# A change to a kernel

A Trainium2 kernel in raw Bass. Each change is traced through the code before it is run; then its result is given, and at the end why.

## The inputs

From the reference program:

~~~python
D_MODEL = 2048
BATCH = 1
SEQ = 256
DEPTH = 2
GRID_W = 64
N_MEM = 256
EPS = 1e-6
RW_HEADS = 16
RW_HEAD = 64
RW_WIDTH = RW_HEADS * RW_HEAD
W_LORA = 64
A_LORA = 64
V_LORA = 32
G_LORA = 160
RW_GN_EPS = 64e-5
AT_HEADS = 16
AT_KV_HEADS = 4
AT_HEAD = 64
AT_Q = AT_HEADS * AT_HEAD
AT_KV = AT_KV_HEADS * AT_HEAD
Q_BLOCK = 128
ROPE_THETA = 10000.0
X_HEADS = 4
X_HEAD = 128
X_WIDTH = X_HEADS * X_HEAD
D_FF = -(-8 * D_MODEL // (3 * 256)) * 256
RW_COLS = 3 * RW_WIDTH + 2 * W_LORA + 2 * A_LORA + G_LORA
AT_COLS = AT_Q + 2 * AT_KV
GATE_COLS = 2 * D_MODEL
IN_COLS = RW_COLS + AT_COLS + GATE_COLS
kernel_name = "bidir_rwkv7_axial_gqa_hybrid"
~~~

The reference program's inputs, by name, type and shape:

~~~text
x: float32 [1, 256, 2048]
mem: float32 [1, 256, 2048]
n_mix_pre: float32 [2, 2048]
n_mix_post: float32 [2, 2048]
n_x_pre: float32 [2, 2048]
n_x_post: float32 [2, 2048]
n_ffn_pre: float32 [2, 2048]
n_ffn_post: float32 [2, 2048]
n_mem: float32 [2, 2048]
w_in: float32 [2, 2048, 9120]
rw_mu_prev: float32 [2, 3488]
rw_mu_next: float32 [2, 3488]
rw_w0: float32 [2, 2, 1024]
rw_w_up: float32 [2, 2, 64, 1024]
rw_a0: float32 [2, 2, 1024]
rw_a_up: float32 [2, 2, 64, 1024]
rw_g_up: float32 [2, 160, 1024]
rw_v0: float32 [1, 1024]
rw_v_down: float32 [1, 1024, 32]
rw_v_up: float32 [1, 32, 1024]
rw_k_k: float32 [2, 1024]
rw_k_a: float32 [2, 1024]
rw_r_k: float32 [2, 16, 64]
rw_ln_w: float32 [2, 1024]
rw_ln_b: float32 [2, 1024]
w_rw_out: float32 [2, 1024, 2048]
at_q_norm: float32 [2, 64]
at_k_norm: float32 [2, 64]
w_at_out: float32 [2, 1024, 2048]
w_o: float32 [2, 2048, 2048]
x_wq: float32 [2, 2048, 512]
x_wkv: float32 [2, 2048, 1024]
x_wo: float32 [2, 512, 2048]
ffn_wg: float32 [2, 2048, 5632]
ffn_wu: float32 [2, 2048, 5632]
ffn_wd: float32 [2, 5632, 2048]
~~~

## The kernel

This version passes the check below. Parts that the changes do not touch are left out, as marked.

~~~python
from contextlib import ExitStack, contextmanager
import numpy as np
import concourse.bass as bass
from concourse import mybir
F32 = mybir.dt.float32
F32R = mybir.dt.float32r
ALU = mybir.AluOpType
ACT = mybir.ActivationFunctionType
AX_X = mybir.AxisListType.X
P = 128
D_MODEL, SEQ, DEPTH, N_MEM = 2048, 256, 2, 256
GRID_W = 64
EPS = 1e-6
# ... lines 14 to 23 left out
D_FF = -(-8 * D_MODEL // (3 * 256)) * 256
# ... lines 25 to 28 left out
TOK = SEQ // P
KD = D_MODEL // P
UNIT = 512
RING = 8
AHEAD = 6
# ... lines 34 to 61 left out
def shape_constants():
# ... lines 63 to 89 left out
    tok = np.arange(SEQ)
    pos = np.stack([tok // GRID_W, tok % GRID_W]).astype(np.float32)
# ... lines 92 to 94 left out
    put("carry", np.broadcast_to((tok % CHUNK != 0).astype(np.float32), (P, SEQ)))
    return out
class Tally:
    def __init__(self, sem, scale=1):
        self.sem, self.count, self.loop, self.scale = sem, 0, None, scale
    def at(self, back=0):
        n = (self.count - back) * self.scale
        return n if self.loop is None else self.loop[0] * (self.loop[1] * self.scale) + n
    def next(self, n=1):
        self.count += n
        return self.at()
# ... lines 106 to 116 left out
def repeat(eng, times, per):
    start = {t: t.count for t in per}
    with eng.Fori(0, times) as i:
        for t, n in per.items():
            t.loop = (i, n)
        yield i
        for t, n in per.items():
            assert t.count - start[t] == n, (t.sem, t.count - start[t], n)
    for t, n in per.items():
        t.loop = None
        t.count = start[t] + times * n
def encoder_kernel(nc, a, out):
    with ExitStack() as ctx:
        def sb(name, shape):
            return ctx.enter_context(nc.sbuf_tensor("sb_" + name, shape, F32))
        def sem(name):
            return ctx.enter_context(nc.semaphore(name))
        with ExitStack() as places:
            ring_parts, opT_parts, arena_parts, streams_parts, y_at_parts = (
                places.enter_context(nc.sbuf_tensor(f"sb_{name}_parts", shape, F32R))
                for name, shape in (("ring", [P, RING, UNIT]), ("opT", [P, KD, SEQ]), ("arena", [P, 14336]),
                                    ("streams", [P, 5, D_MODEL]), ("y_at", [P, PAIRS, SEQ])))
        ring = sb("ring", [P, RING, UNIT])
        opT = sb("opT", [P, KD, SEQ])
        arena = sb("arena", [P, 14336])
        streams = sb("streams", [P, 5, D_MODEL])
        y_at = sb("y_at", [P, PAIRS, SEQ])
        x = streams[:, 1:5:2, :]
        tok_buf = sb("tok_buf", [P, TOK, D_MODEL])
        rows = sb("rows", [P, 2, TOK, UNIT])
# ... lines 147 to 151 left out
        memv = sb("memv", [P, TOK, X_WIDTH])
        const = sb("const", [P, N_CONST])
        cols = sb("cols", [P, DEPTH, N_COLS])
        cols_mix = sb("cols_mix", [P, DEPTH, 28])
        cols_ka = sb("cols_ka", [P, DEPTH, PAIRS])
        vdown = sb("vdown", [P, PAIRS, V_LORA])
        stat = sb("stat", [P, 64])
# ... lines 159 to 170 left out
        v_at = view(3584, TOK, AT_KV)
# ... lines 172 to 191 left out
        tb = tok_buf[:, :, :].rearrange("p a b -> p (a b)")
# ... lines 193 to 224 left out
        prow = view(0, DEPTH, 2, P)
        junk = view(0, D_MODEL)
        gain_row = view(2048, D_MODEL)
# ... lines 228 to 246 left out
        psum = ctx.enter_context(nc.psum_tensor("psum", [P, 8, 512], F32))
        gates = streams[:, 1:5, :].rearrange("p (t b) d -> p t (b d)", t=TOK).rearrange("p t (u n) -> p u t n", n=UNIT)
        acc = psum[:, 0:4, :].rearrange("p (u t) n -> p u t n", t=TOK)
        work = psum[:, 4:8, :]
        gate_acc = psum[:, 6:8, :]
        x_saved = nc.dram_tensor("x_saved", [P, TOK, D_MODEL], F32, kind="Internal").ap()
# ... lines 253 to 265 left out
        s_mem = sem("mem_landed")
        s_mem_free = sem("tok_buf_free_for_mem")
        s_gain = sem("gain_row_landed")
# ... lines 269 to 275 left out
        s_operand = sem("operand_split")
        s_asked = sem("branch_weights_asked_for")
        s_emptied = sem("unit_emptied")
        s_branch = sem("branch_unit_emptied")
        s_gate = sem("gate_unit_emptied")
        s_x_idle = sem("x_idle_from_vector")
        s_x_saved = sem("x_saved_in_dram")
        s_x_back = sem("x_back_in_place")
        s_rows_free = sem("unit_rows_transposed")
        s_full = sem("work_bank_full")
        s_drained = sem("work_bank_drained")
        s_sfull = sem("scan_bank_full")
        s_sdrained = [sem(f"scan_bank{b}_drained") for b in range(SCAN_BANKS)]
        s_pool = sem("pool_result")
        s_for_pool = sem("vector_result_for_pool")
# ... lines 291 to 296 stand in the diff
        s_for_act = sem("vector_result_for_scalar")
        s_from_act = sem("scalar_result_for_vector")
        s_out = sem("output_stored")
        w_in = a["w_in"]
        C_LORA, C_Q = 3 * RW_WIDTH, RW_COLS
        C_KV, C_G = RW_COLS + AT_Q, RW_COLS + AT_COLS
        def slabs_of(w2d, ncols):
            return w2d.rearrange("(s p) (u n) -> u s p n", p=P, n=ncols)
        rows_landed = Tally(s_rows, 16)
        block = ctx.enter_context(nc.Block())
        @block.sync
        def _(sp):
            slab = Tally(s_used)
            sp.dma_start(const[:, :], a["shape_constants"]).then_inc(s_const, 16)
            sp.dma_start(x, a["x"].rearrange("b (t p) d -> p (b t) d", p=P)).then_inc(s_x, 16)
# ... lines 312 to 323 left out
            for l in range(DEPTH):
                mem_w = slabs_of(a["x_wkv"][l], UNIT)
# ... lines 326 to 328 left out
                rkv = slabs_of(w_in[l][:, 0:3 * RW_WIDTH], UNIT)
                with repeat(sp, 3, {slab: 32}) as i:
# ... lines 331 to 334 left out
                lora = slabs_of(w_in[l][:, C_LORA:C_LORA + UNIT], UNIT)
                for s in range(16):
                    load(whole(lora[0, s]))
                qkv = slabs_of(w_in[l][:, C_Q:C_Q + AT_COLS], UNIT)
# ... lines 339 to 341 left out
                gate_w = slabs_of(w_in[l][:, C_G:C_G + 2 * D_MODEL], UNIT)
                wr, wa = slabs_of(a["w_rw_out"][l], UNIT), slabs_of(a["w_at_out"][l], UNIT)
                with repeat(sp, PAIRS, {slab: 16}) as i:
                    for s in range(16):
                        load(whole(gate_w[i, s]))
                with repeat(sp, 4, {slab: 16}) as i:
# ... lines 348 to 351 left out
                wo = slabs_of(a["w_o"][l], UNIT)
                with repeat(sp, 4, {slab: 16}) as i:
                    for s in range(16):
                        load(whole(wo[i, s]))
                xq = slabs_of(a["x_wq"][l], UNIT)
                for s in range(16):
                    load(whole(xq[0, s]))
                xo = slabs_of(a["x_wo"][l], UNIT)
                for u in range(4):
                    for s in range(4):
                        load(whole(xo[u, s]))
                wg, wu = slabs_of(a["ffn_wg"][l], 256), slabs_of(a["ffn_wu"][l], 256)
                t0 = 0
                for tiles in FF_PARTS:
# ... lines 366 to 368 left out
                    with repeat(sp, n // 2, {slab: 32}) as i:
# ... lines 370 to 372 left out
                    wd = slabs_of(a["ffn_wd"][l][t0 * P:(t0 + tiles) * P, :], UNIT)
                    wd_v = wd.rearrange("(i j) s p n -> j i s p n", j=2)
                    with repeat(sp, 2, {slab: 2 * tiles}) as i:
# ... lines 376 to 383 left out
        def _(pool):
            pool.wait_ge(s_rows_zero, 1)
            for l in range(DEPTH):
# ... lines 387 to 422 left out
            landed = Tally(s_lw, 16)
            for_pool = Tally(s_for_pool)
            gain = Tally(s_gain_free)
            for l in range(DEPTH):
                pool.wait_ge(s_mem_free, l + 1)
                pool.dma_start(tok_buf[:, :, :], a["mem"].rearrange("b (t p) d -> p (b t) d", p=P)).then_inc(s_mem, 16)
# ... lines 429 to 432 left out
                with repeat(pool, PAIRS, {landed: n_lw, for_pool: 1}) as i:
# ... lines 434 to 449 left out
                    for d in range(2):
                        for n in (32, 64):
                            in_n = cst(f"in{n}").rearrange("p (h n) -> p h n", h=2).unsqueeze(1).to_broadcast([P, NCH, 2, HEAD])
                            ins = nc.gpsimd.tensor_tensor(OFF[n][:, d].rearrange("p c (h n) -> p c h n", h=2),
                                                          A_c[:, d].unsqueeze(2).to_broadcast([P, NCH, 2, HEAD]), in_n, ALU.mult)
                    ins.then_inc(s_pool, 1)
                for name in ("n_mix_post", "n_x_post", "n_ffn_post"):
                    if name == "n_x_post":
# ... lines 458 to 460 left out
                        pool.dma_start(x, x_saved if l else a["x"].rearrange("b (t p) d -> p (b t) d", p=P)).then_inc(s_x_back, 16)
                    pool.wait_ge(s_gain_free, gain.next())
                    pool.dma_start(gain_row, a[name][l].partition_broadcast(P)).then_inc(s_gain, 16)
        @block.tensor
        def _(pe):
            slab = Tally(s_used)
            split = Tally(s_split)
            ready = Tally(s_operand)
            emptied = Tally(s_emptied)
            branch = Tally(s_branch)
            branch.next(2)
            gate = Tally(s_gate)
            gate.next()
            full = Tally(s_full)
            for_pe = Tally(s_for_pe)
            lw = Tally(s_lw, 16)
            scan = Banks(Tally(s_sfull), s_sdrained)
            scan_before, scan_last, scan_start = None, [None], [0]
            from_act = Tally(s_act_pe)
            exps = Tally(s_exps)
            from_pool = Tally(s_pool)
            def unit(ub, nslab, operand, width=UNIT, wait=True, between=None):
                if wait:
                    if emptied.count >= 2:
                        pe.wait_ge(s_emptied, emptied.at(1))
                    emptied.next()
                for k in range(nslab):
                    slot = slab.count % RING
                    slab.next()
                    pe.wait_ge(s_split, split.next())
                    high, low = operand(k)
                    w_high, w_low = ring_high[:, slot, 0:width], ring_parts[:, slot, 0:width]
                    for tok in range(TOK):
                        c = slice(tok * P, (tok + 1) * P)
                        nc.tensor.matmul(acc[:, ub, tok, 0:width], high[:, c], w_high, start=k == 0, stop=False)
                        nc.tensor.matmul(acc[:, ub, tok, 0:width], high[:, c], w_low, start=False, stop=False)
                        last = nc.tensor.matmul(acc[:, ub, tok, 0:width], low[:, c], w_high, start=False, stop=k == nslab - 1)
                    last.then_inc(s_used, 1)
                    if between and k == nslab // 2 - 1:
                        between()
            def gate_unit():
                pe.wait_ge(s_gate, gate.at())
                gate.next()
                for k in range(KD):
# ... lines 505 to 507 left out
                    for tok in range(TOK):
                        last = nc.tensor.matmul(gate_acc[:, tok, :], opT[:, k, tok * P:(tok + 1) * P], ring[:, slot, :],
                                                start=k == 0, stop=k == KD - 1)
                        if tok == TOK - 1:
                            last.then_inc(s_used, 1)
                        yield
            def settle():
                if emptied.count:
                    pe.wait_ge(s_emptied, emptied.at())
# ... lines 517 to 527 left out
            def transpose_unit(ub, tiles, lag, aligned=False):
                pe.wait_ge(s_emptied, emptied.at(lag))
                for b0 in range(0, len(tiles), 2):
                    def go(bank):
                        for j, w in enumerate(tiles[b0:b0 + 2]):
                            for tok in range(TOK):
                                c0 = (b0 + j) * P
                                last = nc.tensor.transpose(bank[0:w, j * SEQ + tok * P:j * SEQ + (tok + 1) * P],
                                                           rows[:, ub, tok, c0:c0 + w], ident)
                        return last
                    fill(go, aligned and b0 + 2 >= len(tiles))
            def transpose_tok(n_src=TOK):
                for tok in range(TOK):
                    pe.wait_ge(s_for_pe, for_pe.next())
                    for g in range(KD // 4):
                        def go(bank):
                            for j in range(4):
                                k = 4 * g + j
                                last = nc.tensor.transpose(bank[:, j * P:(j + 1) * P], tok_buf[:, tok, k * P:(k + 1) * P], ident)
# ... lines 547 to 577 left out
            for l in range(DEPTH):
# ... lines 579 to 581 left out
            for l in range(DEPTH):
# ... lines 583 to 587 left out
                with repeat(pe, 3, {slab: 32, split: 32, emptied: 2, full: 4}):
# ... lines 589 to 596 left out
                with repeat(pe, 5, {full: 4, for_pe: 2}):
# ... lines 598 to 601 left out
                def scores(g):
                    if g:
                        pe.wait_ge(s_exps, exps.next())
                    for tile in range(2):
                        for h in range(2):
                            r = slice(h * HEAD, (h + 1) * HEAD)
# ... lines 608 to 630 left out
                if l:
                    pe.wait_ge(s_for_pe, for_pe.next())
                    def low(bank):
                        for j in range(PAIRS):
                            last = nc.tensor.matmul(bank[0:V_LORA, 0:SEQ], vdown[:, j, :], v_all[:, j, :],
                                                    start=j == 0, stop=j == PAIRS - 1)
                        return last
                    fill(low, aligned=True)
                pe.wait_ge(s_for_pe, for_pe.next())
                settle()
                with repeat(pe, PAIRS, {scan.tally: PER_PAIR, for_pe: 4, from_act: 2, from_pool: 1, slab: 16, gate: 1, lw: 7 if l else 6}):
# ... lines 642 to 665 left out
                    pe.wait_ge(s_act_pe, from_act.next())
# ... lines 667 to 681 left out
                    pe.wait_ge(s_act_pe, from_act.next())
# ... lines 683 to 772 left out
                    step(KD * TOK)
# ... lines 774 to 782 left out
                with repeat(pe, 4, {slab: 16, split: 16, branch: 2}):
# ... lines 784 to 790 left out
                with repeat(pe, 2, {slab: 32, split: 32, emptied: 2}):
# ... lines 792 to 820 left out
                for tiles in FF_PARTS:
                    settle()
                    for half in range(0, tiles, 8):
                        with repeat(pe, min(8, tiles - half) // 4, {slab: 32, split: 32, emptied: 2, full: 4}):
# ... lines 825 to 828 left out
                    with repeat(pe, 2, {slab: 2 * tiles, split: 2 * tiles, emptied: 2}):
# ... lines 830 to 832 left out
        def _(act):
            slab = Tally(s_used)
            to_split = Tally(None)
            for_act = Tally(s_for_act)
            rows_free = Tally(s_rows_free)
            def high(n):
                for _ in range(n):
# ... lines 840 to 842 left out
                    nc.scalar.activation(ring_high[:, slot, :], ring[:, slot, :], ACT.Copy).then_inc(s_high, 1)
                    to_split.next()
            def operand_high():
                for tok in range(TOK):
                    c = slice(tok * P, (tok + 1) * P)
                    act.wait_ge(s_for_act, for_act.next())
                    nc.scalar.activation(op_high[:, :, c], opT[:, :, c], ACT.Copy).then_inc(s_from_act, 1)
                    from_act.next()
            def unit_rows(ub, nslab, width=UNIT, turned=True, split=None):
                high(nslab if split is None else split)
# ... lines 853 to 856 left out
                act.wait_ge(s_used, slab.next(nslab))
                nc.scalar.activation(rows[:, ub, :, 0:width], acc[:, ub, :, 0:width], ACT.Copy).then_inc(s_emptied, 1)
            def skip(n):
                scan.tally.next(n)
            def sbank(shared=False):
                b, free = scan.now()
                act_bank[0] = b
                if shared:
                    act.wait_ge(s_sdrained[b], free + 1)
                    scan.tally.next()
                else:
                    act.wait_ge(s_sfull, scan.tally.next())
                return psum[:, b, :]
            def sdrain(ins, n=2):
                ins.then_inc(s_sdrained[act_bank[0]], n)
            def turned_pairs(dst, bank):
                src = bank[:, 0:2 * P].rearrange("p (c n) -> p c n", c=2)
                for h in range(2):
                    for odd in range(2):
# ... lines 876 to 889 stand in the diff
                from_act.next()
            def exps(scale, banks, prob):
                act.wait_ge(s_for_act, for_act.next())
                for k in range(8):
                    last = nc.scalar.activation(prob[:, k, :], banks[:, k // 2, (k % 2) * SEQ:(k % 2 + 1) * SEQ], ACT.Exp,
# ... lines 895 to 900 stand in the diff
            for l in range(DEPTH):
                act.wait_ge(s_mem, 16 * (l + 1))
                if l == 0:
                    act.wait_ge(s_x, 16)
                act.wait_ge(s_for_act, for_act.next())
                if l == 0:
                    high(AHEAD)
                rms(tok_buf)
                operand_high()
                unit_rows(0, 16)
                unit_rows(1, 16, turned=False)
                act.wait_ge(s_for_act, for_act.next())
                rms(x)
                operand_high()
                with repeat(act, 3, {slab: 32, to_split: 32, rows_free: 2}):
# ... lines 916 to 920 left out
                unit_rows(1, 16, split=16 - AHEAD)
                with repeat(act, 5, {for_act: 1, from_act: 1}):
                    root(rt_tmp)
                for g in range(AT_KV_HEADS):
                    exps(HEAD ** -0.5, psum[:, 0:4, :], probs[g % 2]).then_inc(s_exps, 1)
                act.wait_ge(s_for_act, for_act.next())
                for d in range(2):
                    r = slice(d * 64, (d + 1) * 64)
                    nc.scalar.activation(lora_in[r, 0, d, :], low_in[r, 0, :], ACT.Tanh)
                nc.scalar.activation(lora_in[:, 2, 0, :], low_in[:, 2, :], ACT.Sigmoid)
                nc.scalar.activation(lora_in[0:32, 2, 1, :], low_in[0:32, 3, :], ACT.Sigmoid).then_inc(s_from_act, 1)
                from_act.next()
                if l:
                    act.wait_ge(s_x_saved, 16 * l)
                with repeat(act, PAIRS, {scan.tally: PER_PAIR, for_act: 5, from_act: 3, slab: 16}) as i:
                    start = scan.tally.count
                    act.wait_ge(s_for_act, for_act.next())
                    if l:
                        nc.scalar.activation(tmp2[:, :], tmp2[:, :], ACT.Sigmoid)
                    nc.scalar.activation(sig, sig, ACT.Sigmoid).then_inc(s_from_act, 1)
                    from_act.next()
                    skip(3 if l else 2)
                    bank = sbank()
                    sdrain(nc.scalar.activation(g_cur[:, :], bank[:, 0:SEQ], ACT.Copy))
# ... lines 945 to 947 left out
                    act.wait_ge(s_for_act, for_act.next())
                    nc.scalar.activation(p_inc, inc, ACT.Exp, scale=-DECAY)
                    nc.scalar.activation(p_inv, inc, ACT.Exp, scale=DECAY)
                    nc.scalar.activation(p_exc, exc, ACT.Exp, scale=-DECAY).then_inc(s_from_act, 1)
                    from_act.next()
                    v_bank = sbank()
                    turned_pairs(Vc[:, :, :].rearrange("p (c k) n -> p c k n", k=2), v_bank)
                    act.wait_ge(s_for_act, for_act.next())
                    for buf, which, src in ((KB, 0, b_side), (KB, 1, E_c), (AR, 0, ar_side[:, 1]), (AR, 1, ar_side[:, 0])):
                        for h in range(2):
                            r = slice(h * HEAD, (h + 1) * HEAD)
                            ins = nc.scalar.activation(buf[r, :, :, which, r], src[r], ACT.Copy)
# ... lines 960 to 962 left out
                    for d in range(2):
                        for c2 in range(0, NCH, 2):
                            bank = sbank()
                            sdrain(nc.scalar.activation(KBt[:, d, c2:c2 + 2].rearrange("p c w n -> p (c w n)"), bank, ACT.Copy))
                    for d in range(2):
                        bank = sbank(shared=True)
                        sdrain(nc.scalar.activation(X2_c[:, :, d], bank.rearrange("p (x c n) -> p x c n", x=2, c=NCH), ACT.Copy), 1)
                    for d in range(2):
                        bank = sbank(shared=True)
                        sdrain(nc.scalar.activation(X_c[:, d].rearrange("p c n -> p (c n)"), bank[:, 256:512], ACT.Copy), 1)
                        skip(1)
                    skip(4)
                    for n in (32, 64):
                        for d in range(2):
                            skip(1)
                            bank = sbank()
                            sdrain(nc.scalar.activation(ET[:, d].rearrange("p c n -> p (c n)"), bank, ACT.Copy))
                        skip(2)
                    for n in range(NCH):
                        bank = sbank()
                        sdrain(nc.scalar.activation(Wc[:, :, :].rearrange("p d n -> p (d n)"), bank[:, 0:P], ACT.Copy))
                        skip(3 if n < NCH - 1 else 2)
                    root(stat[:, 8:12])
                    bank = sbank()
                    turned_pairs(tmp[:, :].rearrange("p (c k n) -> p c k n", k=2, n=CHUNK), bank)
                    skip(PER_PAIR - (scan.tally.count - start))
                    act.wait_ge(s_used, slab.next(16))
                    act.wait_ge(s_for_act, for_act.next())
                    nc.scalar.activation(gates[:, i], gate_acc, ACT.Sigmoid).then_inc(s_gate, 1)
                nc.scalar.activation(op_high[:, 0:PAIRS, :], y_rw, ACT.Copy)
                nc.scalar.activation(op_high[:, PAIRS:2 * PAIRS, :], y_at[:, :, :], ACT.Copy).then_inc(s_from_act, 1)
                from_act.next()
                to_split.next(PAIRS * 16)
                high(AHEAD)
                with repeat(act, 4, {slab: 16, to_split: 16}):
                    high(16)
                    slab.next(16)
                def product(n, nslab, ubs):
# ... lines 1001 to 1013 stand in the diff
                from_act.next()
                act.wait_ge(s_for_act, for_act.next())
                nc.scalar.activation(op_high[:, 0:X_HEADS, :], x_y, ACT.Copy).then_inc(s_from_act, 1)
# ... lines 1017 to 1026 stand in the diff
                        with repeat(act, min(8, tiles - half) // 4, {slab: 32, to_split: 32, rows_free: 2, from_act: 2}):
                            for ub in (1, 0):
                                high(16)
                                act.wait_ge(s_rows_free, rows_free.at(1))
                                rows_free.next()
                                act.wait_ge(s_used, slab.next(16))
                                nc.scalar.activation(rows[:, ub, :, 0:256], acc[:, ub, :, 0:256], ACT.Silu).then_inc(s_from_act, 1)
                                from_act.next()
                    if l == DEPTH - 1 and part == len(FF_PARTS) - 1:
                        high(4 * tiles - AHEAD)
                    else:
                        with repeat(act, 2, {to_split: 2 * tiles}):
                            high(2 * tiles)
# ... lines 1040 to 1045 stand in the diff
            slab = Tally(s_used)
            split = Tally(s_high)
            full = Tally(s_full)
            drained = Tally(s_drained)
            step = Tally(s_dve)
            for_pe = Tally(s_for_pe)
            for_act = Tally(s_for_act)
# ... lines 1053 to 1058 stand in the diff
            dve.sem_inc(s_branch, 2)
            branch.next(2)
            dve_bank = [0]
            for b in range(SCAN_BANKS):
                dve.sem_inc(s_sdrained[b], 2)
            def own(ins):
                ins.then_inc(s_dve, 1)
                dve.wait_ge(s_dve, step.next())
            def to_pe(ins):
                ins.then_inc(s_for_pe, 1)
                for_pe.next()
            def to_act(ins):
                ins.then_inc(s_for_act, 1)
                for_act.next()
            def act_result():
                dve.wait_ge(s_from_act, from_act.next())
# ... lines 1075 to 1092 left out
            def sdrain(ins, n=2, wait=False):
                b = dve_bank[0]
                ins.then_inc(s_sdrained[b], n)
                if wait:
                    own(V.tensor_copy(stat[:, 48:49], stat[:, 0:1]))
            def skipped():
                b, free = scan.now()
                scan.tally.next()
                return b, free + 2
            def shave(q):
                dve.wait_ge(s_sdrained[q[0]], q[1])
            def low(n):
                for _ in range(n):
                    slot = split.count % RING
                    dve.wait_ge(s_high, split.next())
# ... lines 1108 to 1122 stand in the diff
                    for g in range(KD // 4):
                        src = bank().rearrange("p (j n) -> p j n", j=4)
                        dst = opT[:, 4 * g:4 * g + 4, tok * P:(tok + 1) * P]
                        if gains is None:
                            ins = V.tensor_copy(dst, src)
                        else:
                            ins = V.tensor_tensor(dst, src, bc(gains[:, 4 * g:4 * g + 4], P), ALU.mult)
                        drain(ins, wait=g == KD // 4 - 1)
                    nudge_act()
                for tok in range(TOK):
                    c = slice(tok * P, (tok + 1) * P)
# ... lines 1134 to 1147 stand in the diff
            def softmax(scale):
                for _ in range(4):
                    bank()
                scores = work[:, :, :].rearrange("p b (q s) -> p (b q) s", q=2)
                own(V.reduce_max(stat[:, 32:40], scores, AX_X))
                to_act(V.tensor_scalar(stat[:, 16:24], stat[:, 32:40], -scale, None, ALU.mult))
                act_result()
                own(V.reciprocal(stat[:, 40:48], stat[:, 24:32]))
                drain(V.tensor_tensor(prob, prob, bc(stat[:, 40:48], SEQ), ALU.mult), 4)
                for _ in range(4):
                    bank()
                drain(V.tensor_copy(probT, work[:, :, :]), 4)
            own(V.memset(prow, 0.0))
            dve.sem_inc(s_rows_zero, 1)
            own(V.memset(lora_in[:, :, :, :], 0.0))
            dve.wait_ge(s_const, 16)
            for l in range(DEPTH):
# ... lines 1165 to 1167 left out
                own(V.tensor_tensor(cols_mix[:, l, :], colv(l, "rw_mu_prev", 28), colv(l, "rw_mu_next", 28), ALU.add))
                own(V.tensor_scalar(cols_mix[:, l, :], cols_mix[:, l, :], -1.0, 1.0, ALU.mult, ALU.add))
                own(V.tensor_scalar(cols_ka[:, l, :], colv(l, "rw_k_a", PAIRS), -1.0, 1.0, ALU.mult, ALU.add))
            carry = cst("carry")
            for l in range(DEPTH):
# ... lines 1173 to 1176 left out
                nudge_act()
                if l == 0:
                    low(AHEAD)
                norm_rows(tok_buf)
                turned_rows(colv(l, "n_mem", KD))
                low(32)
# ... lines 1183 to 1189 left out
                dve.wait_ge(s_emptied, emptied_now(l, "memv"))
                to_act(V.tensor_copy(memv[:, :, :], rows[:, 1, :, :]))
# ... lines 1192 to 1195 left out
                def shifted(src, t, w, mix, prev, nxt):
                    dst = t
                    own(V.tensor_scalar(dst, src, mix, None, ALU.mult))
                    own(V.scalar_tensor_tensor(dst[:, 1:SEQ], src[:, 0:SEQ - 1], prev, dst[:, 1:SEQ], ALU.mult, ALU.add))
                    return V.scalar_tensor_tensor(dst[:, 0:SEQ - 1], src[:, 1:SEQ], nxt, dst[:, 0:SEQ - 1], ALU.mult, ALU.add)
                with repeat(dve, 3, {full: 4, drained: 4, step: 16, split: 32}) as i:
                    for u in range(2):
                        low((22, 10)[u])
# ... lines 1204 to 1216 left out
                low(22)
# ... lines 1218 to 1228 left out
                for u in range(3):
                    low((16, 16, 4)[u])
# ... lines 1231 to 1240 left out
                own(V.tensor_tensor(opT[:, :, :], opT_parts[:, :, :].bitcast(F32), op_high_f32, ALU.add))
                with repeat(dve, 5, {full: 4, drained: 4, for_pe: 2, for_act: 1, from_act: 1, step: 3}) as i:
# ... lines 1243 to 1246 left out
                    ins = V.tensor_scalar(flat(rt_tmp), src, 1.0 / HEAD, EPS, ALU.mult, ALU.add)
                    to_act(ins)
                    act_result()
                    own(V.reciprocal(flat(rt_tmp), flat(rt_tmp)))
# ... lines 1251 to 1255 left out
                    b2 = lambda t: t.unsqueeze(1).to_broadcast([P, 2, SEQ])
# ... lines 1257 to 1259 left out
                    own(V.tensor_tensor(qk[:, i], qk[:, i], sq_tmp, ALU.add))
# ... lines 1261 to 1267 left out
                def maxima():
                    dve.wait_ge(s_scores, scored.next())
                    own(V.reduce_max(stat[:, 32:40], psum[:, 0:4, :].rearrange("p b (q s) -> p (b q) s", q=2), AX_X))
                    to_act(V.tensor_scalar(stat[:, 16:24], stat[:, 32:40], -HEAD ** -0.5, None, ALU.mult))
                maxima()
                for g in range(AT_KV_HEADS):
                    dve.wait_ge(s_exps, exps.next())
                    own(V.reciprocal(stat[:, 40:48], stat[:, 24:32]))
                    to_pe(V.tensor_tensor(probs[g % 2], probs[g % 2], bc(stat[:, 40:48], SEQ), ALU.mult))
# ... lines 1277 to 1286 left out
                nudge_act()
                for d in range(2):
                    r = slice(d * 64, (d + 1) * 64)
                    own(V.tensor_copy(lora_in[r, 1, d, :], low_in[r, 1, :]))
                own(V.memset(view(0, 4096), 0.0))
                act_result()
# ... lines 1293 to 1295 left out
                with repeat(dve, PAIRS, {scan.tally: PER_PAIR, for_pe: 4, for_act: 5, from_act: 3, step: N_STEP[l]}) as i:
# ... lines 1297 to 1302 left out
                    two = lambda t: t.unsqueeze(1).to_broadcast([P, 2, SEQ])
                    ch = lambda t: t.rearrange("p (c n) -> p c n", c=NCH)
                    for kind, name in enumerate(("rw_w0", "rw_a0")):
                        src = sbank()
                        for d in range(2):
                            ins = V.tensor_scalar(sig[:, 2 * kind + d, :], src[:, d * SEQ:(d + 1) * SEQ], pcol(name, d), None, ALU.add)
# ... lines 1309 to 1312 left out
                    if l:
                        sdrain(V.tensor_scalar(tmp2[:, :], sbank()[:, 0:SEQ], pcol("rw_v0"), None, ALU.add), wait=True)
                    nudge_act()
# ... lines 1316 to 1318 left out
                    act_result()
                    own(V.tensor_tensor_scan(inc[:, 0, :], carry, sig[:, 0, :], 0.0, ALU.mult, ALU.add))
                    own(V.tensor_tensor_scan(p_inc[:, 0, :], carry, sig[:, 1, :], 0.0, ALU.mult, ALU.add))
                    total = ch(p_inc[:, 0, :])[:, :, CHUNK - 1:CHUNK].to_broadcast([P, NCH, CHUNK])
                    own(V.tensor_tensor(ch(exc[:, 1, :]), total, ch(p_inc[:, 0, :]), ALU.subtract))
                    V.tensor_tensor(exc[:, 0, :], inc[:, 0, :], sig[:, 0, :], ALU.subtract)
                    own(V.tensor_tensor(inc[:, 1, :], exc[:, 1, :], sig[:, 1, :], ALU.add))
                    if l:
                        own(V.tensor_tensor(v_cur[:, :], v_first[:, :, :][:, i, :], vT, ALU.subtract))
                        own(V.tensor_tensor(v_cur[:, :], v_cur[:, :], tmp2[:, :], ALU.mult))
                        own(V.tensor_tensor(v_cur[:, :], v_cur[:, :], vT, ALU.add))
# ... lines 1330 to 1332 left out
                    own(V.tensor_scalar(flat(kd), flat(sig[:, 2:4, :]), pcol("rw_k_a"), cols_ka[:, l, :][:, bass.ts(i, 1)], ALU.mult, ALU.add))
                    own(V.tensor_tensor(kd, kd, two(kT), ALU.mult))
                    own(V.tensor_tensor(tmp2[:, :], kd[:, 0, :], kd[:, 1, :], ALU.add))
# ... lines 1336 to 1340 left out
                    own(V.reciprocal(tmp[:, :], tmp[:, :]))
                    own(V.scalar_tensor_tensor(tmp[:, :], p_exc[:, 0, :], -1.0, tmp[:, :], ALU.mult, ALU.mult))
                    nudge_act()
# ... lines 1344 to 1346 left out
                    act_result()
# ... lines 1348 to 1350 left out
                    to_act(V.tensor_tensor(inc, two(rT), p_inc, ALU.mult))
                    pair2 = lambda t: t.unsqueeze(2).to_broadcast([P, t.shape[1], 2, HEAD])
                    halves = lambda t: t.rearrange("p c (h n) -> p c h n", h=2)
                    some = lambda m, k: m.rearrange("p (h n) -> p h n", h=2).unsqueeze(1).to_broadcast([P, k, 2, HEAD])
                    row4 = lambda t, k: t.unsqueeze(1).to_broadcast([P, k, HEAD])
# ... lines 1356 to 1365 left out
                    for d in range(2):
                        ins = V.tensor_tensor(A_c[:, d], src[:, d], row4(before[:, 1 - d], NCH), ALU.mult)
# ... lines 1368 to 1377 left out
                    for d in range(2):
# ... lines 1379 to 1381 left out
                        else:
                            expand(XTA[:, d], XT_c[:, d])
                            to_pe(V.tensor_tensor(eight(E_c), eight(XT_c), row4(cst("ident_head"), 2 * NCH), ALU.add))
# ... lines 1385 to 1389 left out
                    for d in range(2):
                        src = sbank()
                        V.tensor_tensor(E_c[:, d], E_c[:, d], side(src, 0), ALU.add)
                        sdrain(expand(XA[:, d], side(src, 1)), 1)
                        sdrain(expand(XTA[:, d], side(sbank(), 0)))
                    for d in range(2):
                        src = sbank()
                        V.tensor_tensor(E_c[:, d], E_c[:, d], side(src, 0), ALU.add)
                        sdrain(expand(XB[:, d], side(src, 1)))
                    for d in range(2):
                        own(V.tensor_tensor(E_c[:, d], E_c[:, d], side(sbank(), 0), ALU.add))
                        sdrain(expand(EE[:, d], E_c[:, d]))
                    for n in (32, 64):
# ... lines 1403 to 1405 left out
                        for d in range(2):
                            own(V.tensor_tensor(E_c[:, d], E_c[:, d], side(sbank(), 0), ALU.add))
                            sdrain(expand(EE[:, d], E_c[:, d]))
                    for n in range(NCH):
# ... lines 1410 to 1415 left out
                        if n < NCH - 1:
                            if n:
                                own(V.tensor_tensor(flat(St[:, :, :]), flat(St[:, :, :]), src_s[:, 0:P], ALU.add))
# ... lines 1419 to 1423 left out
                        for d, c in enumerate(at):
# ... lines 1425 to 1427 left out
                            else:
                                ins = V.tensor_tensor(Yc[:, c, :], Yc[:, c, :], y, ALU.add)
                        sdrain(ins, wait=n > 0)
                    own(V.reduce_sum(stat[:, 12:16], Yc[:, :, :], AX_X))
                    own(V.tensor_scalar(stat[:, 12:16], stat[:, 12:16], 1.0 / HEAD, None, ALU.mult))
                    own(V.tensor_tensor(Yc[:, :, :], Yc[:, :, :], bc(stat[:, 12:16], HEAD), ALU.subtract))
                    own(V.tensor_tensor(ch(p_inv[:, 0, :]), Yc[:, :, :], Yc[:, :, :], ALU.mult))
                    own(V.reduce_sum(stat[:, 12:16], ch(p_inv[:, 0, :]), AX_X))
                    to_act(V.tensor_scalar(stat[:, 8:12], stat[:, 12:16], 1.0 / HEAD, GN_EPS, ALU.mult, ALU.add))
                    act_result()
                    own(V.reciprocal(stat[:, 12:16], stat[:, 8:12]))
                    to_pe(V.tensor_tensor(Yc[:, :, :], Yc[:, :, :], bc(stat[:, 12:16], HEAD), ALU.mult))
                    shave(skipped())
                    shave(g_ready)
                    own(V.tensor_scalar(tmp[:, :], tmp[:, :], pcol("rw_ln_w"), pcol("rw_ln_b"), ALU.mult, ALU.add))
                    own(V.tensor_tensor(tmp[:, :], tmp[:, :], kT, ALU.add))
                    own(V.tensor_tensor(y_rw[:, i, :], tmp[:, :], g_cur[:, :], ALU.mult))
                    nudge_act()
# ... lines 1446 to 1451 left out
                act_result()
                V.tensor_tensor(tiles8(streams_parts[:, 0, :]), y_rw, op_high_f32[:, 0:PAIRS, :], ALU.subtract)
                V.tensor_tensor(y_at_parts[:, :, :], y_at[:, :, :], op_high_f32[:, PAIRS:2 * PAIRS, :], ALU.subtract).then_inc(s_operand, 1)
                low(AHEAD)
                slab.count = slab_now(l, "gates")
                with repeat(dve, 4, {slab: 16, split: 16, branch: 2, step: 1}) as i:
                    tb_i = tok_buf[:, :, :].rearrange("p t (i n) -> p i t n", i=4)[:, i]
                    gate_a, gate_b = gates[:, 0:4][:, i], gates[:, 4:8][:, i]
                    low(8)
                    dve.wait_ge(s_used, slab.next(8))
                    V.tensor_tensor(tb_i, acc[:, 0], gate_a, ALU.mult).then_inc(s_branch, 1)
                    branch.next()
                    low(8)
                    dve.wait_ge(s_used, slab.next(8))
                    V.tensor_tensor(gate_b, acc[:, 1], gate_b, ALU.mult).then_inc(s_branch, 1)
                    dve.wait_ge(s_branch, branch.next())
                    own(V.tensor_tensor(tb_i, tb_i, gate_b, ALU.add))
                dve.sem_inc(s_x_idle, 1)
                for tok in range(TOK):
# ... lines 1471 to 1480 stand in the diff
                for b in range(2):
                    src = bank().rearrange("p (j n) -> p j n", j=2)
                    if b:
                        V.tensor_copy(x_q[:, 2:3, :], src[:, 0:1, :]).then_inc(s_rows_free, 1)
                        drain(V.tensor_copy(x_q[:, 3:4, :], src[:, 1:2, :]), aligned=True)
                    else:
                        drain(V.tensor_copy(x_q[:, 0:2, :], src))
                dve.sem_inc(s_gain_free, 1)
                softmax(X_HEAD ** -0.5)
                for b2 in range(2):
                    drain(V.tensor_copy(x_y[:, 2 * b2:2 * b2 + 2, :], bank().rearrange("p (j n) -> p j n", j=2)), aligned=b2 == 1, wait=b2 == 1)
# ... lines 1492 to 1500 stand in the diff
                slab.count = slab_now(l, "ffn")
                for part, tiles in enumerate(FF_PARTS):
                    for half in range(0, tiles, 8):
                        b = half // 8
                        quads = lambda t: t.rearrange("p (i j t) n -> p j i t n", j=2, t=2)
                        with repeat(dve, min(8, tiles - half) // 4, {slab: 32, split: 32, full: 4, drained: 4, from_act: 2, step: 2}) as i:
                            for j, ub in enumerate((1, 0)):
                                low((16, 10)[j])
                                act_result()
                                slab.next(16)
                                V.tensor_tensor(rows[:, ub, :, 0:256], acc[:, ub, :, 256:512], rows[:, ub, :, 0:256], ALU.mult).then_inc(s_emptied, 1)
                                if j == 0:
                                    low(6)
                                src = bank().rearrange("p (t n) -> p t n", t=2)
                                own(V.tensor_copy(quads(hid_high[b])[:, j][:, i], src))
                                dve.sem_inc(s_rows_free, 1)
                                drain(V.tensor_tensor(quads(hid_low[b])[:, j][:, i], src, quads(hid_high_f32[b])[:, j][:, i], ALU.subtract), aligned=j == 1)
                    def down(i, ahead=0):
                        for j, ub in enumerate((1, 0)):
                            low(tiles - (ahead if j else 0))
                            dve.wait_ge(s_used, slab.next(tiles))
                            c = tok_buf[:, :, :].rearrange("p t (i j n) -> p j i t n", i=2, j=2)[:, j][:, i]
                            if part == 0:
                                V.tensor_copy(c, acc[:, ub]).then_inc(s_emptied, 1)
                            else:
                                V.tensor_tensor(c, c, acc[:, ub], ALU.add).then_inc(s_emptied, 1)
                    if l == DEPTH - 1 and part == len(FF_PARTS) - 1:
                        down(0)
                        down(1, AHEAD)
                    else:
                        with repeat(dve, 2, {slab: 2 * tiles, split: 2 * tiles, step: 0}) as i:
# ... lines 1532 to 1538 stand in the diff
    before = {"z": 192, "gates": 192 + 128, "ffn": 192 + 128 + 64 + 64 + 16 + 16}[where]
    return l * SLABS + before
SLABS = 192 + 128 + 64 + 64 + 16 + 16 + 16 * 22 + 4 * sum(FF_PARTS)
UNITS = 2 + 10 + 4 + 1 + 4 + 22 + 4 * len(FF_PARTS)
def emptied_now(l, where):
    n = {"memv": 2, "wo": 16, "xo": 21, "end": UNITS}[where]
    return l * UNITS + n
_INS = ["x", "mem", "n_mix_pre", "n_mix_post", "n_x_pre", "n_x_post", "n_ffn_pre", "n_ffn_post", "n_mem", "w_in",
        "rw_mu_prev", "rw_mu_next", "rw_w0", "rw_w_up", "rw_a0", "rw_a_up", "rw_g_up", "rw_v0", "rw_v_down", "rw_v_up",
        "rw_k_k", "rw_k_a", "rw_r_k", "rw_ln_w", "rw_ln_b", "w_rw_out", "at_q_norm", "at_k_norm", "w_at_out", "w_o",
        "x_wq", "x_wkv", "x_wo", "ffn_wg", "ffn_wu", "ffn_wd"]
def kernel(**inputs):
    import numpy as _np
    import concourse.bacc as _bacc
    from concourse import mybir as _mybir
    from concourse.bass_utils import run_bass_kernel_spmd as _run
# ... lines 1555 to 1561 left out
    out = nc.dram_tensor("out_0_dram", (1, SEQ, D_MODEL), _mybir.dt.float32, kind="ExternalOutput").ap()
# ... lines 1563 to 1565 left out
~~~

## The check

Each version is built for the chip and then run in the instruction-level simulator with its race detector on. The run must end, and the outputs must be finite and agree with the reference within bounds. A version can fail by a data race, a semaphore race, a deadlock, NaN or inf, wrong values, a read of memory that it has not written, or a refusal by the build. The simulator fills memory that was never written with NaN and refuses most reads of bytes that still belong to an earlier tile. The race detector takes semaphore waits and drains, with what follows from them, as order. Queue order serves between TensorE's matmuls and transposes, except in the row-tile case below; on another engine it does not order a compute instruction's write after an earlier compute instruction's read, whatever the distance. It also counts as data races, when nothing orders them, two engines on one PSUM bank and 32-partition quadrant, reads included; two matmuls from different row tiles of one tiling mode into one bank and quadrant; and two Pool instructions in which different Q7 cores both read or both write the same 16 partitions, the cores being counted from each operand's start partition. A wait on an engine's compute instruction covers its earlier compute instructions. Most reads of SBUF or PSUM bytes last written under another tensor's name are refused, padding included.

## Change 1, to the kernel above

~~~diff
--- before.py
+++ after.py
@@ -291,6 +291,8 @@
         s_act_pe = sem("scalar_result_for_tensor")
         s_scores = sem("group_scores_full")
         s_exps = sem("group_scores_exponentiated")
+        s_squared = sem("unit_squared")
+        s_x_tile = sem("x_tile_updated")
         s_act = sem("scalar_step")
         s_dve = sem("vector_step")
         s_for_pe = sem("vector_result_for_tensor")
@@ -876,14 +878,13 @@
                         ins = nc.scalar.activation(dst[h * HEAD:(h + 1) * HEAD, :, odd, :],
                                                    src[odd * HEAD:(odd + 1) * HEAD, :, h * HEAD:(h + 1) * HEAD], ACT.Copy)
                 sdrain(ins)
-            def rms(src):
+            def rms(src, updated=False):
                 for tok in range(TOK):
+                    if updated:
+                        act.wait_ge(s_x_tile, x_tile.next())
                     nc.scalar.activation(junk, src[:, tok, :], ACT.Square, accum_out=stat[:, tok:tok + 1]).then_inc(s_from_act, 1)
-                    if tok == 0:
-                        act.wait_ge(s_from_act, from_act.next())
-                    else:
-                        from_act.next()
-                root(stat[:, 2:4])
+                    from_act.next()
+                    root(stat[:, 2 + tok:3 + tok])
             def root(v):
                 act.wait_ge(s_for_act, for_act.next())
                 nc.scalar.activation(v, v, ACT.Sqrt).then_inc(s_from_act, 1)
@@ -895,6 +896,7 @@
                                                 bias=stat[:, 16 + k:17 + k], scale=scale, accum_out=stat[:, 24 + k:25 + k])
                 return last
             from_act = Tally(s_from_act)
+            x_tile = Tally(s_x_tile)
             scan = Banks(Tally(s_sfull), s_sdrained)
             act_bank = [0]
             act.sem_inc(s_gate, 1)
@@ -1001,13 +1003,14 @@
                     for j in range(n):
                         high(nslab)
                         act.wait_ge(s_used, slab.next(nslab))
-                        nc.scalar.activation(tok_buf[:, :, j * UNIT:(j + 1) * UNIT], acc[:, ubs[j]], ACT.Copy).then_inc(s_emptied, 1)
+                        for tok in range(TOK):
+                            ins = nc.scalar.activation(junk[:, (2 * j + tok) % 4 * UNIT:((2 * j + tok) % 4 + 1) * UNIT], acc[:, ubs[j], tok], ACT.Square,
+                                                       accum_out=stat[:, 52 + 4 * tok + j:53 + 4 * tok + j])
+                        ins.then_inc(s_squared, 1)
                 operand_high()
                 product(4, 16, (0, 1, 0, 1))
-                act.wait_ge(s_emptied, emptied_now(l, "wo"))
-                rms(tok_buf)
-                act.wait_ge(s_for_act, for_act.next())
-                rms(x)
+                root(stat[:, 2:4])
+                rms(x, updated=True)
                 operand_high()
                 unit_rows(0, 16, split=16 - AHEAD)
                 exps(X_HEAD ** -0.5, work, prob).then_inc(s_from_act, 1)
@@ -1017,10 +1020,8 @@
                 from_act.next()
                 high(AHEAD)
                 product(4, 4, (1, 0, 1, 0))
-                act.wait_ge(s_emptied, emptied_now(l, "xo"))
-                rms(tok_buf)
-                act.wait_ge(s_for_act, for_act.next())
-                rms(x)
+                root(stat[:, 2:4])
+                rms(x, updated=True)
                 operand_high()
                 for part, tiles in enumerate(FF_PARTS):
                     for half in range(0, tiles, 8):
@@ -1040,6 +1041,7 @@
                     slab.next(4 * tiles)
                 act.wait_ge(s_for_act, for_act.next())
                 rms(tok_buf)
+                x_tile.next(2)
         @block.vector
         def _(dve):
             V = nc.vector
@@ -1053,6 +1055,7 @@
             from_act = Tally(s_from_act)
             gain = Tally(s_gain, 16)
             scored = Tally(s_scores)
+            squared = Tally(s_squared)
             exps = Tally(s_exps)
             scan = Banks(Tally(s_sfull), s_sdrained)
             branch = Tally(s_branch)
@@ -1108,15 +1111,16 @@
                     V.tensor_tensor(ring_parts[:, slot, :], ring[:, slot, :], ring_high_f32[:, slot, :], ALU.subtract).then_inc(s_split, 1)
             def bc(ap, n):
                 return ap.unsqueeze(2).to_broadcast([ap.shape[0], ap.shape[1], n])
-            def rms_scale():
+            def rms_scale(tok, n=1, squared=True):
+                v = lambda c: stat[:, c + tok:c + tok + n]
+                if squared:
+                    act_result()
+                to_act(V.tensor_scalar(v(2), v(0), 1.0 / D_MODEL, EPS, ALU.mult, ALU.add))
                 act_result()
-                act_result()
-                to_act(V.tensor_scalar(stat[:, 2:4], stat[:, 0:2], 1.0 / D_MODEL, EPS, ALU.mult, ALU.add))
-                act_result()
-                own(V.reciprocal(stat[:, 4:6], stat[:, 2:4]))
+                own(V.reciprocal(v(4), v(2)))
             def norm_rows(src):
-                rms_scale()
                 for tok in range(TOK):
+                    rms_scale(tok)
                     to_pe(V.tensor_scalar(tok_buf[:, tok, :], src[:, tok, :], stat[:, 4 + tok:5 + tok], None, ALU.mult))
             def turned_rows(gains=None):
                 for tok in range(TOK):
@@ -1134,14 +1138,27 @@
                     act_result()
                     ins = V.tensor_tensor(opT_parts[:, :, c], opT[:, :, c], op_high_f32[:, :, c], ALU.subtract)
                 ins.then_inc(s_operand, 1)
-            def post_norm(name):
-                rms_scale()
-                if name == "n_mix_post":
-                    dve.wait_ge(s_x_back, 16 * (l + 1))
+            def units_by_gains(nslab, ubs):
+                dve.wait_ge(s_gain, gain.next())
+                for j in range(4):
+                    low(nslab)
+                    dve.wait_ge(s_squared, squared.next())
+                    c = slice(j * UNIT, (j + 1) * UNIT)
+                    V.tensor_tensor(tok_buf[:, :, c], acc[:, ubs[j]], gain_row[:, c].unsqueeze(1).to_broadcast([P, TOK, UNIT]),
+                                    ALU.mult).then_inc(s_emptied, 1)
+            def post_norm():
+                own(V.reduce_sum(stat[:, 0:2], stat[:, 52:60].rearrange("p (t j) -> p t j", t=TOK), AX_X))
+                rms_scale(0, TOK, squared=False)
+                for tok in range(TOK):
+                    V.scalar_tensor_tensor(x[:, tok, :], tok_buf[:, tok, :], stat[:, 4 + tok:5 + tok], x[:, tok, :],
+                                           ALU.mult, ALU.add).then_inc(s_x_tile, 1)
+            def post_norm_rows():
                 dve.wait_ge(s_gain, gain.next())
                 for tok in range(TOK):
+                    rms_scale(tok)
                     own(V.scalar_tensor_tensor(tok_buf[:, tok, :], tok_buf[:, tok, :], stat[:, 4 + tok:5 + tok], gain_row, ALU.mult, ALU.mult))
-                    own(V.tensor_tensor(x[:, tok, :], x[:, tok, :], tok_buf[:, tok, :], ALU.add))
+                    ins = V.tensor_tensor(x[:, tok, :], x[:, tok, :], tok_buf[:, tok, :], ALU.add)
+                    ins.then_inc(s_x_tile, 1)
             def nudge_act():
                 dve.sem_inc(s_for_act, 1)
                 for_act.next()
@@ -1471,10 +1488,9 @@
                     dve.sem_inc(s_for_pe, 1)
                     for_pe.next()
                 turned_rows()
-                with repeat(dve, 2, {split: 32}):
-                    low(32)
-                post_norm("n_mix_post")
-                nudge_act()
+                units_by_gains(16, (0, 1, 0, 1))
+                dve.wait_ge(s_x_back, 16 * (l + 1))
+                post_norm()
                 norm_rows(x)
                 turned_rows(colv(l, "n_x_pre", KD))
                 low(16 - AHEAD)
@@ -1492,9 +1508,9 @@
                 nudge_act()
                 act_result()
                 V.tensor_tensor(xy_low, x_y, op_high_f32[:, 0:X_HEADS, :], ALU.subtract).then_inc(s_operand, 1)
-                low(AHEAD + 16)
-                post_norm("n_x_post")
-                nudge_act()
+                low(AHEAD)
+                units_by_gains(4, (1, 0, 1, 0))
+                post_norm()
                 norm_rows(x)
                 turned_rows(colv(l, "n_ffn_pre", KD))
                 dve.sem_inc(s_gain_free, 1)
@@ -1532,7 +1548,8 @@
                             down(i)
                 dve.wait_ge(s_emptied, emptied_now(l, "end"))
                 nudge_act()
-                post_norm("n_ffn_post")
+                post_norm_rows()
+                dve.wait_ge(s_x_tile, 6 * (l + 1))
             dve.sem_inc(s_out, 1)
 N_STEP = {0: 36, 1: 38}
 def slab_now(l, where):
~~~

### Trace

1. The hunks in order.
   - Two semaphores, `s_squared` and `s_x_tile`, are added.
   - ACT `rms` takes the root per token tile, drops its own `s_from_act` wait, and may wait on `s_x_tile`.
   - ACT gets an `x_tile` tally.
   - `product` squares `acc` into quarters of `junk`, sums into `stat[:, 52:60]`, and increments `s_squared` instead of `s_emptied`.
   - The two `rms(tok_buf)` calls and their `s_emptied` waits become `root(stat[:, 2:4])` and `rms(x, updated=True)`. `x_tile.next(2)` is added at layer end.
   - The vector engine gets a `squared` tally. `rms_scale` works per tile, and `units_by_gains`, `post_norm` and `post_norm_rows` replace the old `post_norm`.
   - The callers of these change, and `dve.wait_ge(s_x_tile, 6 * (l + 1))` ends a layer.

2. Counts of `s_from_act` and `s_for_act`. A plain `rms` now gives square, root, square, root: four `s_from_act` increments and two `s_for_act` waits. `norm_rows` calls `rms_scale(tok)` twice, giving four `act_result` and two `to_act`. After a product, ACT runs one root and then `rms(x)`: five increments and three waits. The vector side has `post_norm` with `squared=False` (one and one), then `norm_rows` (four and two): five and three. The removed `nudge_act` calls pair with the removed ACT waits. At layer end the nudge and its wait both remain. The extra `own` calls lie outside every `repeat`, so no `step` constant changes.

3. With the wait after the first square gone, do two squares write `junk` unordered? Square 0 increments `s_from_act`, `act_result` waits for it, `to_act` increments `s_for_act`, and `root` waits for that before square 1. The chain through the vector engine orders them. The same chain orders `stat[:, tok]` and `stat[:, 2 + tok]`.

4. `junk` inside `product`. The index `(2 * j + tok) % 4` gives quarters 0,1 / 2,3 / 0,1 / 2,3. Does j=2 overwrite quarter 0 unordered after j=0? Square j=0 increments `s_squared`, the vector multiply waits for it and increments `s_emptied`, and PE waits `emptied.at(1)` before unit 2. ACT then waits that unit's `s_used`. Ordered; j=3 likewise. The full-width `rms(x)` follows the root, whose `s_for_act` comes after the vector engine has met the fourth `s_squared`.

5. Does `junk` (arena elements 0 to 2047), now written while PE multiplies, overlap an operand? The first product uses `op_high` and `opT_parts`; the latter is a separate tensor. `op_high` spans 4096 elements. The passing code has no vector `s_gain_free` increment printed between the branch loop and the mix `post_norm`, so the mix gain row at 2048 to 4095 may land while `op_high` is live. A contiguous 4096-element view clear of that range cannot lie in 0 to 2047. The same holds for `ring_high`. The second product also reads `xy_low`, whose place is left out, so overlap cannot be excluded from the printed lines. `x_y` itself is last read before `s_operand`, which precedes `s_used`.

6. PSUM. `acc[:, 0]` is banks 0 and 1, `acc[:, 1]` banks 2 and 3. ACT reads unit j after `s_used`; the vector engine reads it after `s_squared`, whose increment sits on the tok 1 square and covers tok 0. ACT may already read unit j+1, in the other two banks. PE reuses unit j's banks only after the vector multiply's `s_emptied`. The Trainium skill's PSUM page makes bank and quadrant the unit of collision, reads against reads included; no pair shares one here.

7. `s_emptied` now has a different incrementing engine. Can the xq copy's increment on ACT meet a wait meant for a vector one? The xq unit needs `x` normalised after the fourth vector multiply, so all four increments precede it. The xo multiplies follow transposed rows from that copy. Totals remain 16 and 21 per layer position, matching `emptied_now`.

8. Ring progress. Mix: the vector engine entered 6 slabs ahead. For j=0, `low(16)` covers slabs 6 to 21; slab 21 needs slab 13 used, inside unit 0. For j=1 it covers 22 to 37, needing at most slab 29, inside unit 1. For the last, 54 to 69 needs 61, inside unit 3, which waits only for unit 1's multiply, already issued. Second product: `low(6)`, then slabs 6–9, 10–13, 14–17, 18–21, needing slabs 1, 5, 9 and 13. Slab 9 is in unit 2, needing unit 0's multiply; slab 13 needs unit 1's. Both were issued earlier. The sums 64 and 22 equal the old counts. No cycle.

9. Gain and `x`. `units_by_gains` waits `s_gain` before its first multiply. Pool issues the mix gain before the `s_x_back` transfer, and the x gain after the `s_gain_free` that follows the x_q drains, so both arrive without this product. Is `gain_row` reloaded while still read? `own(V.reduce_sum(...))` after the multiplies waits for its completion, covering them before any later `s_gain_free`. `x` is first updated after `s_x_back`.

10. `tok_buf`. The multiplies overwrite what PE transposed; `turned_rows` waited for every transpose bank. In `post_norm`, the `own` covers the multiply writes before they are read. Then `norm_rows(x)` overwrites `tok_buf[:, 0, :]` after the update read it: is that write-after-read ordered? The update increments `s_x_tile`, ACT waits 1, squares, and `act_result` waits for that. Tile 1 goes through value 2. The same chain covers reads of `x` and reuse of `stat[:, 4 + tok]`.

11. `stat` and operands. Columns 52 to 59 fit in 64; the printed scratch uses column 48. All eight are written before `reduce_sum`, and `p (t j)` with t outer matches `52 + 4 * tok + j`. The multiply has one PSUM input and one SBUF input, legal for VectorE. Square over each 512-wide piece, summed over four, gives the old row sum. Scaling after the gain gives the same product.

12. Layer end. `x_tile` counts 4 from the two `rms(x)` and 2 skipped: 6 per layer. The vector increments are 2+2+2, so the final wait of 6 or 12 is met by its own last add, which then precedes the next layer and `s_out`. In `post_norm_rows`, tile 0's write does not touch tile 1, which ACT is still squaring.

13. Weighing. No printed line gives a fault. The riskiest new access is the `junk` write during a product. Its reuse closes on `act.wait_ge(s_used, slab.next(nslab))`, and its placement on the gain-row argument for `op_high`; only the unseen place of `xy_low` remains, which would be a data race. The forecast is a pass.

Verdict before the run: it passes the check (chance of passing: 86 in 100).

### Result

The version passed the check.

## Why change 1 passed

A near version failed with a data race:

~~~text
RaceCondition: Single-core race (core 0)
WRITE(sb_tok_buf) without proper synchronization with prior op READ(sb_tok_buf) which is DVE instruction #2217, but this WRITE is only synchronized with DVE instructions through #2216. The current op is SDMA packets on SWDGE queue 0 (qPoolDynamic) engines 0,1,2,3,4,5,6,7,8,9,10,11,12,13,14,15 (#105 on engine 0).
Prior Instruction I-22804 : DVE TensorTensor wait:S[vector_step]>=425 out=[dt.float32@sb_streams_set+6144:[[10240, 128], [1, 2048]]] in=[dt.float32@sb_streams_set+6144:[[10240, 128], [1, 2048]], dt.float32@sb_tok_buf_set+2048:[[4096, 128], [1, 2048]]] op=AluOpType.add  update:S[x_tile_updated]++1
[cut]
~~~

From that version to this one:

~~~diff
--- before.py
+++ after.py
@@ -1550,5 +1550,5 @@
                 nudge_act()
                 post_norm_rows()
-            dve.wait_ge(s_x_tile, 6 * DEPTH)
+                dve.wait_ge(s_x_tile, 6 * (l + 1))
             dve.sem_inc(s_out, 1)
 N_STEP = {0: 36, 1: 38}
~~~

The place where this could most easily break is the end of a layer. The last vector instruction of `post_norm_rows` is the `V.tensor_tensor(x[:, tok, :], x[:, tok, :], tok_buf[:, tok, :], ALU.add)` of tile 1. It reads `tok_buf`, and it is not wrapped in `own`; it only increments `s_x_tile`. In the next layer Pool waits `s_mem_free` at `l + 1` and then loads `mem` into `tok_buf`. The increment of `s_mem_free` stands in lines left out, presumably a bare semaphore increment at the layer's start.

The line that keeps it right is `dve.wait_ge(s_x_tile, 6 * (l + 1))` inside the layer loop. Two adds per normalisation and three normalisations give 6 per layer, so layer 0 ends only once that add has completed.

The near version waited `6 * DEPTH` once, after the loop, so nothing covered layer 0's last add. The message names this pair: a write of `sb_tok_buf` by SDMA on `qPoolDynamic` against a vector add that reads `sb_tok_buf_set+2048` (tile 1) and updates `x_tile_updated`, with order reaching only one vector instruction short of it. The deciding rule is the check's: the race detector takes semaphore waits and drains, with what follows from them, as order, and the add's place in the vector queue does not show that its read is done before Pool's DMA writes, so a wait on its completion is needed.

On a chip. No chip run of this version is shown, and a pass in the simulator leaves that open.

The trace in hindsight. The forecast was right. Step 12 met the deciding line, saying the add "then precedes the next layer and `s_out`", but did not name the Pool load of `mem` into `tok_buf` that the wait holds back. Step 13 ranked the `junk` write as riskiest; the near version's failure was at the layer end instead. The recounted numbers hold: five increments and three waits after a product, 64 and 22 slabs, 6 per layer. Step 5 rested on left-out views for `op_high`, `ring_high` and `xy_low`; the pass settles in the simulator that no race arises there. Step 9 leaned partly on the left-out Pool lines before the `s_x_back` transfer.

To carry over. When an instruction loses its `own` wait or a later wait on its engine goes, look past the loop's end for the next iteration's DMA that overwrites what it reads, and check that a completion wait stands inside the loop, not only after it.
